# A change to a kernel

A Trainium2 kernel in Tile for eight cores. Each change is traced through the code before it is run; then its result is given, and at the end why.

## The inputs

From the reference program:

~~~python
D_MODEL = 1024
BATCH = 1
SEQ = 512
DEPTH = 2
CHUNK = 64
N_META = 16
N_A_LAYERS = DEPTH // 2
N_B_LAYERS = DEPTH - N_A_LAYERS
D_RNN = 3 * D_MODEL // 2
N_LRU_BLOCKS = 16
LRU_BLOCK = D_RNN // N_LRU_BLOCKS
LRU_C = 8.0
CONV_A_WIDTH = 4
N_FOX_HEADS = 16
FOX_HEAD_DIM = D_MODEL // N_FOX_HEADS
Q_BLOCK = 128
D_FF = ((8 * D_MODEL // 3 + 255) // 256) * 256
CONV_F_WIDTH = 3
DN_ALPHA = (2 * DEPTH) ** 0.25
DN_BETA = (8 * DEPTH) ** -0.25
LN_EPS = 1e-5
kernel_name = "yoco_rglru_fox_convffn_deepnorm"
_drawn_inputs = setup_float32
def setup_float32(seed: int = 0) -> dict:
    key = jax.random.key(0)
    ks = jax.random.split(key, 24)
    f32 = jnp.float32
    d = D_MODEL
    def nrm(k, shape, scale):
        return jax.random.normal(k, shape, f32) * scale
    u = jax.random.uniform(ks[9], (N_A_LAYERS, D_RNN), f32, 0.9, 0.999)
    a0 = u ** (1.0 / LRU_C)
    lam = jnp.log(a0) - jnp.log1p(-a0)
    kv_w = jnp.concatenate([
        nrm(ks[11], (d, d), d ** -0.5),
        nrm(ks[12], (d, d), d ** -0.5 * DN_BETA),
        nrm(ks[13], (d, N_FOX_HEADS), d ** -0.5),
    ], axis=1)
    return {
        "x": nrm(ks[0], (BATCH, SEQ, d), 1.0),
        "meta": nrm(ks[1], (N_META, d), 1.0),
        "a_w_in": nrm(ks[2], (N_A_LAYERS, d, 2 * D_RNN), d ** -0.5),
        "a_conv_w": nrm(ks[3], (N_A_LAYERS, CONV_A_WIDTH, D_RNN), CONV_A_WIDTH ** -0.5),
        "a_conv_b": nrm(ks[4], (N_A_LAYERS, D_RNN), 0.02),
        "a_w_r": nrm(ks[5], (N_A_LAYERS, N_LRU_BLOCKS, LRU_BLOCK, LRU_BLOCK), LRU_BLOCK ** -0.5),
        "a_b_r": nrm(ks[6], (N_A_LAYERS, D_RNN), 0.02),
        "a_w_i": nrm(ks[7], (N_A_LAYERS, N_LRU_BLOCKS, LRU_BLOCK, LRU_BLOCK), LRU_BLOCK ** -0.5),
        "a_b_i": nrm(ks[8], (N_A_LAYERS, D_RNN), 0.02),
        "a_lambda": lam,
        "a_w_out": nrm(ks[10], (N_A_LAYERS, D_RNN, d), D_RNN ** -0.5 * DN_BETA),
        "kv_w": kv_w,
        "kv_f_b": jax.random.uniform(ks[14], (N_FOX_HEADS,), f32, 1.0, 4.0),
        "b_w_in": nrm(ks[15], (N_B_LAYERS, d, 2 * d), d ** -0.5),
        "b_w_out": nrm(ks[16], (N_B_LAYERS, d, d), d ** -0.5 * DN_BETA),
        "f_w_in": nrm(ks[17], (DEPTH, d, 2 * D_FF), d ** -0.5),
        "f_conv_w": nrm(ks[18], (DEPTH, CONV_F_WIDTH, 2 * D_FF), CONV_F_WIDTH ** -0.5),
        "f_conv_b": nrm(ks[19], (DEPTH, 2 * D_FF), 0.02),
        "f_w_out": nrm(ks[20], (DEPTH, D_FF, d), D_FF ** -0.5 * DN_BETA),
        "ln1_g": 1.0 + nrm(ks[21], (DEPTH, d), 0.02),
        "ln1_b": nrm(ks[22], (DEPTH, d), 0.02),
        "ln2_g": 1.0 + nrm(ks[23], (DEPTH, d), 0.02),
        "ln2_b": nrm(jax.random.fold_in(key, 99), (DEPTH, d), 0.02),
    }
def setup_float32(seed=0):
    import zlib
    import numpy as np
    out = dict(_drawn_inputs(seed))
    spreads = {}
    factors = {'a_b_r': 64.0,
     'a_b_i': 58.895,
     'kv_f_b': 166.704,
     'f_conv_b': 6.282,
     'kv_w': 3.006,
     'b_w_in': 4.486,
     'b_w_out': 3.584}
    for name, (base, spread) in spreads.items():
        noise = np.random.default_rng([zlib.crc32(name.encode()), seed]).standard_normal(out[name].shape)
        drawn = base * np.exp(spread * noise) if base else spread * noise
        out[name] = __import__('jax').numpy.asarray(drawn.astype(out[name].dtype))
    for name, factor in factors.items():
        out[name] = (out[name] * factor).astype(out[name].dtype)
    return out
def setup_inputs():
    return {k: jnp.asarray(v).astype(jnp.bfloat16) for k, v in setup_float32(0).items()}
~~~

## The kernel

This version passes the check below.

~~~python
import contextlib
from concourse import bass, masks, mybir
ACT = mybir.ActivationFunctionType
OP = mybir.AluOpType
BF = mybir.dt.bfloat16
F32 = mybir.dt.float32
T = 264
S = 33
NB = 2
Q = 88
QT = ((0, Q), (Q, Q), (2 * Q, Q))
ALPHA = 4.0 ** 0.25
EPS = 1e-5
ALL8 = ("core_a", "core_b", "hbm")
def input_shard_spec():
    return {
        "a_conv_w": (None, None, ALL8),
        "a_conv_b": (None, ALL8),
        "a_w_r": (None, ALL8, None, None),
        "a_b_r": (None, ALL8),
        "a_w_i": (None, ALL8, None, None),
        "a_b_i": (None, ALL8),
        "a_lambda": (None, ALL8),
        "a_w_out": (None, None, ALL8),
        "kv_f_b": (ALL8,),
        "b_w_out": (None, None, ALL8),
        "f_w_out": (None, None, ALL8),
    }
def kernel(tc, ins, outs):
    nc = tc.nc
    out = outs[0]
    V, A, G, PE, SP = nc.vector, nc.scalar, nc.gpsimd, nc.tensor, nc.sync
    with (
        tc.sbuf_pool(name="keep", bufs=1) as keep,
        tc.sbuf_pool(name="work", bufs=2) as work,
        tc.psum_pool(name="psum", bufs=1) as psum,
        contextlib.ExitStack() as stack,
    ):
        early_cm = contextlib.ExitStack()
        early = early_cm.enter_context(tc.sbuf_pool(name="early", bufs=1))
        def kt(shape, dt, name):
            return keep.tile(shape, dt, name=name)
        def mm(dt=F32, shape=None):
            return psum.tile(shape or [128, 512], dt, name="mm", tag="mm", bufs=6)
        pid = nc.sync.partition_id()
        pid_v = nc.vector.partition_id()
        xin = []
        for b in range(NB):
            xin.append(early.tile([128, 3, 1024], BF, name=f"xin{b}"))
        x = ins["x"][0]
        SP.dma_start(out=xin[0][0:16, 0, :], in_=ins["meta"][:, :])
        SP.dma_start(out=xin[0][16:128, 0, :], in_=x[0:112, :])
        SP.dma_start(out=xin[0][:, 1, :], in_=x[112:240, :])
        SP.dma_start(out=xin[0][0:8, 2, :], in_=x[240:248, :])
        wA = early.tile([128, 8, 384], BF, name="wA")
        wA_src = ins["a_w_in"][0].rearrange("(c p) n -> p c n", p=128)
        for off, col in ((192, 1536), (0, 0)):
            SP.dma_start(out=wA[:, :, off : off + 192], in_=wA_src[:, :, bass.ds(pid * 192 + col, 192)])
        SP.dma_start(out=xin[1][:, 0, :], in_=x[248:376, :])
        SP.dma_start(out=xin[1][:, 1, :], in_=x[376:504, :])
        SP.dma_start(out=xin[1][0:8, 2, :], in_=x[504:512, :])
        rowsA = kt([16, 96], BF, "rowsA")
        A.dma_start(out=rowsA[0:8, :], in_=ins["a_conv_w"][0].rearrange("k (j p) -> (k j) p", j=2))
        for i, nm in enumerate(("a_conv_b", "a_b_r", "a_b_i", "a_lambda")):
            A.dma_start(out=rowsA[8 + 2 * i : 10 + 2 * i, :], in_=ins[nm][0].rearrange("(j p) -> j p", j=2))
        wR = kt([96, 2, 96], BF, "wR")
        wI = kt([96, 2, 96], BF, "wI")
        A.dma_start(out=wR[:], in_=ins["a_w_r"][0].rearrange("j c d -> c j d"))
        A.dma_start(out=wI[:], in_=ins["a_w_i"][0].rearrange("j c d -> c j d"))
        rowsL = kt([64, 128], BF, "rowsL")
        for i, nm in enumerate(("ln1_g", "ln1_b", "ln2_g", "ln2_b")):
            A.dma_start(out=rowsL[16 * i : 16 * i + 16, :], in_=ins[nm].rearrange("l (c p) -> (l c) p", p=128))
        rowsF = kt([16, 352], BF, "rowsF")
        for g in range(2):
            SP.dma_start(
                out=rowsF[6 * g : 6 * g + 6, :],
                in_=ins["f_conv_w"].rearrange("l k n -> (l k) n")[:, bass.ds(pid * 352 + g * 2816, 352)],
            )
            SP.dma_start(
                out=rowsF[12 + 2 * g : 14 + 2 * g, :],
                in_=ins["f_conv_b"][:, bass.ds(pid * 352 + g * 2816, 352)],
            )
        fb = kt([128, 1], BF, "fb")
        for h in range(2):
            A.dma_start(out=fb[64 * h : 64 * h + 64, :], in_=ins["kv_f_b"][h : h + 1].partition_broadcast(64))
        wAo = kt([96, 16, 128], BF, "wAo")
        SP.dma_start(out=wAo[:], in_=ins["a_w_out"][0].rearrange("(k p) d -> p k d", p=96))
        wfi, wfo = [], []
        for l in range(2):
            wfi.append(kt([128, 8, 704], BF, f"wfi{l}"))
            wfo.append(kt([128, 3, 8, 128], BF, f"wfo{l}"))
        def load_ffn(l):
            src = ins["f_w_in"][l].rearrange("(c p) n -> p c n", p=128)
            for half in range(2):
                for g in range(2):
                    cs = slice(4 * half, 4 * half + 4)
                    SP.dma_start(
                        out=wfi[l][:, cs, 352 * g : 352 * g + 352],
                        in_=src[:, cs, bass.ds(pid * 352 + g * 2816, 352)],
                    )
            so = ins["f_w_out"][l].rearrange("(r q) d -> q r d", r=8)
            for m in range(3):
                n = 128 if m < 2 else 96
                SP.dma_start(out=wfo[l][:n, m, :, :], in_=so[128 * m : 128 * m + n])
        load_ffn(0)
        wq = kt([128, 8, 128], BF, "wq")
        wg = kt([128, 8, 128], BF, "wg")
        wk = kt([128, 8, 128], BF, "wk")
        wv = kt([128, 8, 128], BF, "wv")
        wf2 = kt([128, 8, 2], BF, "wf2")
        wbo = kt([128, 8, 128], BF, "wbo")
        kv_src = ins["kv_w"].rearrange("(c p) n -> p c n", p=128)
        b_src = ins["b_w_in"][0].rearrange("(c p) n -> p c n", p=128)
        SP.dma_start(out=wk[:], in_=kv_src[:, :, bass.ds(pid * 128, 128)])
        SP.dma_start(out=wq[:], in_=b_src[:, :, bass.ds(pid * 128, 128)])
        SP.dma_start(out=wf2[:], in_=kv_src[:, :, bass.ds(pid * 2 + 2048, 2)])
        SP.dma_start(out=wv[:], in_=kv_src[:, :, bass.ds(pid * 128 + 1024, 128)])
        SP.dma_start(out=wg[:], in_=b_src[:, :, bass.ds(pid * 128 + 1024, 128)])
        SP.dma_start(out=wbo[:], in_=ins["b_w_out"][0].rearrange("(k p) d -> p k d", p=128))
        load_ffn(1)
        ident = kt([128, 128], BF, "ident")
        masks.make_identity(nc, ident[:])
        cmask = kt([Q, Q], BF, "cmask")
        masks.make_causal_mask(nc, cmask[:], -1e30)
        onesD = kt([128, 128], BF, "onesD")
        V.memset(onesD[:], 1.0 / 1024)
        onesT = kt([128, T], F32, "onesT")
        V.memset(onesT[:], 1.0)
        mhalf = kt([128, S], F32, "mhalf")
        V.memset(mhalf[:], -0.5)
        zA = kt([96, 2, 3 + NB * T], BF, "zA")
        V.memset(zA[:, :, 0:3], 0.0)
        zF1 = kt([128, 6, 2 + NB * T], BF, "zF")
        zF = [zF1, zF1]
        V.memset(zF1[:, :, 0:2], 0.0)
        wfp = kt([128, 8, 128], BF, "wfp")
        G.memset(wfp[:], 0.0)
        qa = [kt([128, NB * T], BF, f"qa{h}") for h in range(2)]
        ka = [kt([128, NB * T], BF, f"ka{h}") for h in range(2)]
        for h in range(2):
            G.memset(qa[h][64:128, :], 0.0)
            G.memset(ka[h][64:128, :], 0.0)
            G.memset(qa[h][64:65, :], 1.0)
            G.memset(qa[h][96:97, :], 1.0)
        pA = kt([96, 16], F32, "pA")
        pL = kt([128, 4, 2, 8], F32, "pL")
        pF = kt([128, 3, 16], F32, "pF")
        def flip(dst, src, n_out, n_in):
            ps = mm(BF, [128, 1024])
            PE.transpose(ps[:n_out, :n_in], src, ident[:n_in, :n_in])
            V.tensor_copy(dst, ps[:n_out, :n_in])
        hT0 = [early.tile([128, 8, T], BF, name=f"hT0_{b}") for b in range(NB)]
        def transpose_x(b):
            for c in range(0, 8, 2):
                ps = mm(BF, [128, 1024])
                for k in range(2):
                    for i, n in ((0, 128), (1, 128), (2, 8)):
                        PE.transpose(
                            ps[:, k * T + i * 128 : k * T + i * 128 + n],
                            xin[b][:n, i, (c + k) * 128 : (c + k + 1) * 128],
                            ident[:n, :n],
                        )
                dst = hT0[b][:, c : c + 2, :].rearrange("p c t -> p (c t)")
                (V.tensor_copy if c % 4 == 0 else A.copy)(dst, ps[:, : 2 * T])
        transpose_x(0)
        flip(pA[:], rowsA[:], 96, 16)
        lam = pA[:, 14:16]
        spw = kt([96, 6, 2], F32, "spw")
        A.activation(spw[:, 0, :], lam, ACT.Abs)
        A.activation(spw[:, 1, :], spw[:, 0, :], ACT.Exp, scale=-1.0)
        V.tensor_scalar(spw[:, 2, :], spw[:, 1, :], 1.0, None, OP.add)
        A.activation(spw[:, 3, :], spw[:, 2, :], ACT.Ln)
        V.tensor_scalar(spw[:, 4, :], spw[:, 2, :], -1.0, 1e-30, OP.add, OP.max)
        V.reciprocal(spw[:, 5, :], spw[:, 4, :])
        V.tensor_tensor(spw[:, 3, :], spw[:, 3, :], spw[:, 1, :], OP.mult)
        V.tensor_tensor(spw[:, 3, :], spw[:, 3, :], spw[:, 5, :], OP.mult)
        V.tensor_scalar(spw[:, 0, :], lam, -1.0, 0.0, OP.mult, OP.max)
        sp4 = kt([96, 2], F32, "sp4")
        nsp4 = kt([96, 2], F32, "nsp4")
        V.tensor_tensor(spw[:, 3, :], spw[:, 3, :], spw[:, 0, :], OP.add)
        V.tensor_scalar(sp4[:], spw[:, 3, :], 4.0, None, OP.mult)
        V.tensor_scalar(nsp4[:], spw[:, 3, :], -4.0, None, OP.mult)
        hbri = kt([96, 4], F32, "hbri")
        V.tensor_scalar(hbri[:], pA[:, 10:14], 0.5, None, OP.mult)
        dg = kt([96, 8, 96], BF, "dg")
        for i in range(8):
            V.tensor_scalar(dg[:, i, :], ident[:96, :96], pA[:, i : i + 1], None, OP.mult)
        hidA = [kt([128, 8, 2, T], BF, f"hidA{b}") for b in range(NB)]
        Yr = [[kt([128, 8, S], BF, f"Y{s}_{b}") for b in range(NB)] for s in range(4)]
        H = [[kt([128, 8, 8, S], BF, f"H{s}_{b}") for b in range(NB)] for s in range(2)]
        H.append(H[0])
        hidF = [
            [[kt([128 if m < 2 else 96, 8, T], BF, f"hidF{l}_{b}_{m}") for m in range(3)] for b in range(NB)]
            for l in range(1)
        ]
        hidF.append(hidF[0])
        Oh = [t[:, :, 0, :] for t in hidA]
        OUT = [nc.dram_tensor(f"rows{b}", [S, 8, 1024], BF) for b in range(NB)]
        shared = (
            [t[:] for t in hidA]
            + [t[:, :, :] for t in OUT]
            + [t[:] for s in Yr for t in s]
            + [t[:] for s in H[:2] for t in s]
            + [t[:] for b in hidF[0] for t in b]
        )
        with tc.collective(replica_groups=[list(range(8))], shared_outs=shared, sems=32) as cc:
            sems = iter(cc.sems)
            def gather(dst, src, ndim=2):
                sem = next(sems)
                inc = cc.remote_dma_broadcast_einops(dst, src, remote_sem=sem, repeat="R p f -> S p R f")
                cc.wait_inc(sem, inc, acquire=[dst])
            def scatter(dst, src):
                sem = next(sems)
                inc = cc.remote_dma_broadcast_einops(dst, src, remote_sem=sem, rearrange="R p S f -> S p R f")
                cc.wait_inc(sem, inc, acquire=[dst])
            hlast = [0.0, 0.0]
            hlk = kt([96, 2], F32, "hlk")
            def mixer_in(b):
                gg = early.tile([96, 2, T], BF, name="gg", bufs=2)
                rc = early.tile([96, 2, T], BF, name="rc", bufs=2)
                tr = early.tile([96, 2, T], F32, name="tr", bufs=2)
                ti = early.tile([96, 2, T], F32, name="ti", bufs=2)
                av = early.tile([96, 2, T], F32, name="av", bufs=2)
                th = early.tile([96, 2, T], F32, name="th", bufs=2)
                hid = early.tile([96, 2, T], BF, name="hid", bufs=2)
                for j in range(2):
                    ps = mm()
                    for c in range(8):
                        PE.matmul(
                            ps[:96, :T], wA[:, c, 192 + 96 * j : 288 + 96 * j], hT0[b][:, c, :], start=c == 0, stop=c == 7
                        )
                    A.copy(zA[:, j, 3 + b * T : 3 + b * T + T], ps[:96, :T])
                for j in range(2):
                    ps = mm()
                    for c in range(8):
                        PE.matmul(ps[:96, :T], wA[:, c, 96 * j : 96 + 96 * j], hT0[b][:, c, :], start=c == 0, stop=c == 7)
                    A.activation(gg[:, j, :], ps[:96, :T], ACT.Gelu_apprx_tanh)
                for j in range(2):
                    ps = mm()
                    for k in range(4):
                        PE.matmul(
                            ps[:96, :T], dg[:, 2 * k + j, :], zA[:, j, b * T + k : b * T + k + T], start=k == 0, stop=k == 3
                        )
                    V.tensor_scalar(rc[:, j, :], ps[:96, :T], pA[:, 8 + j : 9 + j], None, OP.add)
                for j in range(2):
                    for w, dst, q in ((wR, tr, 0), (wI, ti, 2)):
                        ps = mm()
                        PE.matmul(ps[:96, :T], w[:, j, :], rc[:, j, :], start=True, stop=True)
                        A.activation(dst[:, j, :], ps[:96, :T], ACT.Tanh, scale=0.5, bias=hbri[:, q + j : q + j + 1])
                for j in range(2):
                    A.activation(th[:, j, :], tr[:, j, :], ACT.Tanh, scale=sp4[:, j : j + 1], bias=sp4[:, j : j + 1])
                for j in range(2):
                    A.activation(av[:, j, :], tr[:, j, :], ACT.Exp, scale=nsp4[:, j : j + 1], bias=nsp4[:, j : j + 1])
                V.tensor_tensor(tr[:], av[:], av[:], OP.mult)
                V.scalar_tensor_tensor(th[:], tr[:], 1.0, th[:], OP.add, OP.mult)
                V.scalar_tensor_tensor(ti[:], ti[:], 1.0, rc[:], OP.add, OP.mult)
                A.activation(th[:], th[:], ACT.Sqrt, scale=0.25)
                V.tensor_tensor(ti[:], ti[:], th[:], OP.mult)
                for j in range(2):
                    V.tensor_tensor_scan(tr[:, j, :], av[:, j, :], ti[:, j, :], hlast[j], OP.mult, OP.add)
                    hlast[j] = hlk[:, j : j + 1]
                    V.tensor_copy(hlk[:, j : j + 1], tr[:, j, T - 1 : T])
                V.tensor_tensor(hid[:], tr[:], gg[:], OP.mult)
                gather(
                    hidA[b][:96].rearrange("p r j t -> p r (j t)"), hid[:].rearrange("p j t -> p (j t)")
                )
            def project(s, b, pairs):
                ps = mm()
                n = len(pairs)
                for i, (w, r) in enumerate(pairs):
                    PE.matmul(ps[:, :T], w, r, start=i == 0, stop=i == n - 1)
                yb = work.tile([128, 8, S], BF, name="yb")
                A.copy(yb[:].rearrange("p s t -> p (s t)"), ps[:, :T])
                scatter(Yr[s][b][:], yb[:])
            def bcast(ap, n):
                return ap.unsqueeze(1).to_broadcast([128, n, S])
            def layer_norm(s, b, res, which, l):
                y = Yr[s][b]
                rs = work.tile([128, 8, 2, S], BF, name="rs")
                V.scalar_tensor_tensor(rs[:, :, 0, :], res, ALPHA, y[:], OP.mult, OP.add)
                V.tensor_tensor(rs[:, :, 1, :], rs[:, :, 0, :], rs[:, :, 0, :], OP.mult)
                ps = mm()
                for c in range(8):
                    PE.matmul(
                        ps[:, : 2 * S], onesD[:], rs[:, c, :, :].rearrange("p a t -> p (a t)"), start=c == 0, stop=c == 7
                    )
                st = work.tile([128, 4, S], F32, name="st")
                V.tensor_copy(st[:, 0:2, :].rearrange("p a t -> p (a t)"), ps[:, : 2 * S])
                V.scalar_tensor_tensor(st[:, 2, :], st[:, 0, :], -1.0, st[:, 0, :], OP.mult, OP.mult)
                V.tensor_tensor(st[:, 2, :], st[:, 2, :], st[:, 1, :], OP.add)
                V.tensor_scalar(st[:, 2, :], st[:, 2, :], 0.0, EPS, OP.max, OP.add)
                G.tensor_tensor(st[:, 3, :], st[:, 2, :], mhalf[:], OP.pow)
                d = work.tile([128, 8, S], F32, name="lnd")
                hb = work.tile([128, 8, S], BF, name="hb", bufs=8)
                g = pL[:, 2 * which, l, :].unsqueeze(2).to_broadcast([128, 8, S])
                be = pL[:, 2 * which + 1, l, :].unsqueeze(2).to_broadcast([128, 8, S])
                V.tensor_tensor(d[:], rs[:, :, 0, :], bcast(st[:, 0, :], 8), OP.subtract)
                V.tensor_tensor(d[:], d[:], bcast(st[:, 3, :], 8), OP.mult)
                V.tensor_tensor(d[:], d[:], g, OP.mult)
                V.tensor_tensor(hb[:], d[:], be, OP.add)
                return hb
            def spread(s, b, hb):
                gather(
                    H[s][b][:].rearrange("p r c t -> p r (c t)"), hb[:].rearrange("p c t -> p (c t)")
                )
            def ffn_in(l, b, hsrc):
                for m in range(3):
                    n = 128 if m < 2 else 96
                    acc = []
                    for g in range(2):
                        i = 3 * g + m
                        ps = mm()
                        for c in range(8):
                            PE.matmul(
                                ps[:n, :T],
                                wfi[l][:, c, 352 * g + 128 * m : 352 * g + 128 * m + n],
                                hsrc[:, :, c, :],
                                start=c == 0,
                                stop=c == 7,
                            )
                        wcol = lambda k: pF[:n, m, 6 * g + 3 * l + k : 6 * g + 3 * l + k + 1]
                        y0 = work.tile([128, T], F32, name=f"cv{g}", bufs=3)
                        A.copy(zF[l][:n, i, 2 + b * T : 2 + b * T + T], ps[:n, :T])
                        A.activation(y0[:n, :], ps[:n, :T], ACT.Copy, scale=wcol(2))
                        for k in (1, 0):
                            V.scalar_tensor_tensor(
                                y0[:n, :], zF[l][:n, i, b * T + k : b * T + k + T], wcol(k), y0[:n, :], OP.mult, OP.add
                            )
                        acc.append(y0)
                    bcol = lambda g: pF[:n, m, 12 + 2 * g + l : 13 + 2 * g + l]
                    gl = work.tile([128, T], F32, name="gl")
                    A.activation(gl[:n, :], acc[0][:n, :], ACT.Gelu_apprx_tanh, bias=bcol(0))
                    hd = work.tile([128, T], BF, name="hd", bufs=4)
                    V.scalar_tensor_tensor(hd[:n, :], acc[1][:n, :], bcol(1), gl[:n, :], OP.add, OP.mult)
                    gather(hidF[l][b][m][:], hd[:n, :])
            def ffn_out(l, b, s):
                pairs = []
                for m in range(3):
                    n = 128 if m < 2 else 96
                    for r in range(8):
                        pairs.append((wfo[l][:n, m, r, :], hidF[l][b][m][:, r, :]))
                project(s, b, pairs)
            vt = {}
            clast = [0.0]
            tg = [None, None]
            def qkv(b, hsrc):
                bs = slice(b * T, b * T + T)
                def proj(w):
                    ps = mm()
                    for c in range(8):
                        PE.matmul(ps[:, :T], w[:, c, :], hsrc[:, :, c, :], start=c == 0, stop=c == 7)
                    return ps
                ps = proj(wfp)
                f = [late.tile([128, T], F32, name=f"f{i}") for i in range(5)]
                A.activation(f[0][:], ps[:, :T], ACT.Identity, bias=fbf[:])
                A.activation(f[1][:], ps[:, :T], ACT.Abs, bias=fbf[:])
                A.activation(f[1][:], f[1][:], ACT.Exp, scale=-1.0)
                A.activation(f[1][:], f[1][:], ACT.Ln, bias=1.0)
                V.tensor_scalar(f[0][:], f[0][:], 0.0, None, OP.min)
                V.tensor_tensor(f[2][:], f[1][:], f[0][:], OP.subtract)
                V.tensor_tensor_scan(f[3][:], onesT[:], f[2][:], clast[0], OP.mult, OP.add)
                clast[0] = f[3][:, T - 1 : T]
                hi = late.tile([128, T], BF, name="chi")
                lo = late.tile([128, T], BF, name="clo")
                V.tensor_scalar(hi[:], f[3][:], 8.0, None, OP.mult)
                V.scalar_tensor_tensor(lo[:], f[3][:], 8.0, hi[:], OP.mult, OP.subtract)
                for h in range(2):
                    V.tensor_copy(ka[h][64:65, bs], hi[64 * h : 64 * h + 1, :])
                    V.tensor_copy(ka[h][96:97, bs], lo[64 * h + 32 : 64 * h + 33, :])
                ps = proj(wk)
                for h in range(2):
                    (A.copy if h else V.tensor_copy)(ka[h][0:64, bs], ps[64 * h : 64 * h + 64, :T])
                ps = proj(wq)
                for h in range(2):
                    (A.copy if h else V.tensor_copy)(qa[h][0:64, bs], ps[64 * h : 64 * h + 64, :T])
                ps = proj(wv)
                vT = late.tile([128, T], BF, name="vT")
                V.tensor_copy(vT[:], ps[:, :T])
                ps = mm(BF, [128, 1024])
                for j in range(3):
                    PE.transpose(ps[:Q, j * 128 : j * 128 + 128], vT[:, j * Q : j * Q + Q], ident[:])
                v = keep.tile([Q, 3, 128], BF, name=f"v{b}")
                V.tensor_copy(v[:].rearrange("k j d -> k (j d)"), ps[:Q, : 3 * 128])
                vt[b] = v
                ps = proj(wg)
                t = late.tile([128, T], F32, name="tg")
                A.activation(t[:], ps[:, :T], ACT.Tanh, scale=0.5)
                tg[b] = t
            def attend(b):
                ops = mm()
                for j, (o, n) in enumerate(QT):
                    q0 = b * T + o
                    end = q0 + n
                    for h in range(2):
                        if end <= 512:
                            sp = mm()
                        else:
                            sp = psum.tile([128, 1024], F32, name="wide", tag="wide", bufs=1)
                        for k0 in range(0, end, 512):
                            k1 = min(end, k0 + 512)
                            d0 = max(q0, k0)
                            PE.matmul(sp[:n, k0:k1], qa[h][:, q0:end], ka[h][:, k0:k1], start=True, stop=d0 >= k1)
                            if d0 < k1:
                                PE.matmul(
                                    sp[:n, d0:k1], ident[:n, :n], cmask[:n, d0 - q0 : k1 - q0], start=False, stop=True
                                )
                        sm = late.tile([128, 4], F32, name="sm", bufs=4)
                        p = late.tile([Q, NB * T], BF, name="p")
                        V.reduce_max(sm[:n, 0:1], sp[:n, :end], axis=mybir.AxisListType.X)
                        V.tensor_scalar(sm[:n, 1:2], sm[:n, 0:1], -0.125, None, OP.mult)
                        A.activation(
                            p[:n, :end], sp[:n, :end], ACT.Exp, scale=0.125, bias=sm[:n, 1:2], accum_out=sm[:n, 2:3]
                        )
                        V.reciprocal(sm[:n, 3:4], sm[:n, 2:3])
                        dgp = late.tile([Q, Q], BF, name="dgp", bufs=3)
                        V.tensor_scalar(dgp[:n, :n], ident[:n, :n], sm[:n, 3:4], 0.5, OP.mult, OP.mult)
                        pts = []
                        for kb in range(b + 1):
                            nk = 3 if kb < b else j + 1
                            tp = mm()
                            pt = late.tile([Q, 3, Q], BF, name="pt", bufs=4)
                            for kj in range(nk):
                                ko, kn = QT[kj]
                                PE.matmul(
                                    tp[:kn, kj * Q : kj * Q + n],
                                    p[:n, kb * T + ko : kb * T + ko + kn],
                                    dgp[:n, :n],
                                    start=True,
                                    stop=True,
                                )
                            V.tensor_copy(pt[:, 0:nk, :].rearrange("p k q -> p (k q)"), tp[:Q, : nk * Q])
                            for kj in range(nk):
                                pts.append((kb, kj, pt))
                        for i, (kb, kj, pt) in enumerate(pts):
                            kn = QT[kj][1]
                            PE.matmul(
                                ops[64 * h : 64 * h + 64, o : o + n],
                                vt[kb][:kn, kj, 64 * h : 64 * h + 64],
                                pt[:kn, kj, :n],
                                start=i == 0,
                                stop=i == len(pts) - 1,
                            )
                og = late.tile([128, T], BF, name="og")
                V.scalar_tensor_tensor(og[:], tg[b][:], 1.0, ops[:, :T], OP.add, OP.mult)
                gather(Oh[b], og[:])
            def finish_block(b, hb):
                ps = mm(BF, [128, 1024])
                for c in range(8):
                    PE.transpose(ps[:S, c * 128 : c * 128 + 128], hb[:, c, :], ident[:, :])
                ob = work.tile([S, 1024], BF, name="ob")
                A.copy(ob[:], ps[:S, :])
                gather(OUT[b][:, :, :], ob[:])
                if b == 0:
                    SP.dma_start(out=out[0, 0:17, :], in_=OUT[0][16:33, 0, :])
                    SP.dma_start(out=out[0, 17:248, :].rearrange("(r p) d -> p r d", p=S), in_=OUT[0][:, 1:8, :])
                else:
                    SP.dma_start(out=out[0, 248:512, :].rearrange("(r p) d -> p r d", p=S), in_=OUT[1][:, :, :])
            mixer_in(0)
            transpose_x(1)
            flip(pL[:].rearrange("p a l c -> p (a l c)"), rowsL[:], 128, 64)
            for m in range(3):
                n = 128 if m < 2 else 96
                flip(pF[:n, m, :], rowsF[:, 128 * m : 128 * m + n], n, 16)
            fbf = kt([128, 1], F32, "fbf")
            V.tensor_copy(fbf[:], fb[:])
            for i in range(4):
                V.tensor_copy(wfp[:, :, 32 * i : 32 * i + 1], wf2[:, :, i // 2 : i // 2 + 1])
            mixer_in(1)
            hres = [None, None]
            late = None
            for b in range(NB):
                project(0, b, [(wAo[:, k, :], hidA[b][:96, k // 2, k % 2, :]) for k in range(16)])
                xr = work.tile([128, 8, S], BF, name="xr")
                V.tensor_copy(xr[:], hT0[b][:, :, bass.ds(pid_v * S, S)])
                hres[b] = layer_norm(0, b, xr[:], 0, 0)
                spread(0, b, hres[b])
            early_cm.close()
            late = stack.enter_context(tc.sbuf_pool(name="late", bufs=2, reuse_waits="tile"))
            for b in range(NB):
                ffn_in(0, b, H[0][b])
                ffn_out(0, b, 1)
                hres[b] = layer_norm(1, b, hres[b][:], 1, 0)
                spread(1, b, hres[b])
            for b in range(NB):
                qkv(b, H[1][b])
                attend(b)
                project(2, b, [(wbo[:, k, :], Oh[b][:, k, :]) for k in range(8)])
                hres[b] = layer_norm(2, b, hres[b][:], 0, 1)
                spread(2, b, hres[b])
            for b in range(NB):
                ffn_in(1, b, H[2][b])
                ffn_out(1, b, 3)
                hres[b] = layer_norm(3, b, hres[b][:], 1, 1)
                finish_block(b, hres[b])
~~~

## The check

Each version is built for the chip and then run in the instruction-level simulator with its race detector on. The run must end, and the outputs must be finite and agree with the reference within bounds. A version can fail by a data race, a semaphore race, a deadlock, NaN or inf, wrong values, a read of memory that it has not written, or a refusal by the build. The simulator fills memory that was never written with NaN and refuses most reads of bytes that still belong to an earlier tile. Tile gives a tile its slot at its first write; tiles of one tag take their slots in the order in which the code first writes them, while other ready work may be reordered; a deadlock over slots is found when the kernel is built. The race detector takes semaphore waits and drains, with what follows from them, as order. Queue order serves between TensorE's matmuls and transposes, except in the row-tile case below; on another engine it does not order a compute instruction's write after an earlier compute instruction's read, whatever the distance. It also counts as data races, when nothing orders them, two engines on one PSUM bank and 32-partition quadrant, reads included; two matmuls from different row tiles of one tiling mode into one bank and quadrant; and two Pool instructions in which different Q7 cores both read or both write the same 16 partitions, the cores being counted from each operand's start partition. A wait on an engine's compute instruction covers its earlier compute instructions. Most reads of SBUF or PSUM bytes last written under another tensor's name are refused, padding included.

## Change 1, to the kernel above

~~~diff
--- before.py
+++ after.py
@@ -60,64 +60,68 @@
         SP.dma_start(out=xin[1][:, 1, :], in_=x[376:504, :])
         SP.dma_start(out=xin[1][0:8, 2, :], in_=x[504:512, :])
         rowsA = kt([16, 96], BF, "rowsA")
-        A.dma_start(out=rowsA[0:8, :], in_=ins["a_conv_w"][0].rearrange("k (j p) -> (k j) p", j=2))
+        G.dma_start(out=rowsA[0:8, :], in_=ins["a_conv_w"][0].rearrange("k (j p) -> (k j) p", j=2))
         for i, nm in enumerate(("a_conv_b", "a_b_r", "a_b_i", "a_lambda")):
-            A.dma_start(out=rowsA[8 + 2 * i : 10 + 2 * i, :], in_=ins[nm][0].rearrange("(j p) -> j p", j=2))
+            G.dma_start(out=rowsA[8 + 2 * i : 10 + 2 * i, :], in_=ins[nm][0].rearrange("(j p) -> j p", j=2))
         wR = kt([96, 2, 96], BF, "wR")
         wI = kt([96, 2, 96], BF, "wI")
-        A.dma_start(out=wR[:], in_=ins["a_w_r"][0].rearrange("j c d -> c j d"))
-        A.dma_start(out=wI[:], in_=ins["a_w_i"][0].rearrange("j c d -> c j d"))
-        rowsL = kt([64, 128], BF, "rowsL")
-        for i, nm in enumerate(("ln1_g", "ln1_b", "ln2_g", "ln2_b")):
-            A.dma_start(out=rowsL[16 * i : 16 * i + 16, :], in_=ins[nm].rearrange("l (c p) -> (l c) p", p=128))
-        rowsF = kt([16, 352], BF, "rowsF")
-        for g in range(2):
-            SP.dma_start(
-                out=rowsF[6 * g : 6 * g + 6, :],
-                in_=ins["f_conv_w"].rearrange("l k n -> (l k) n")[:, bass.ds(pid * 352 + g * 2816, 352)],
-            )
-            SP.dma_start(
-                out=rowsF[12 + 2 * g : 14 + 2 * g, :],
-                in_=ins["f_conv_b"][:, bass.ds(pid * 352 + g * 2816, 352)],
-            )
-        fb = kt([128, 1], BF, "fb")
-        for h in range(2):
-            A.dma_start(out=fb[64 * h : 64 * h + 64, :], in_=ins["kv_f_b"][h : h + 1].partition_broadcast(64))
+        SP.dma_start(out=wR[:], in_=ins["a_w_r"][0].rearrange("j c d -> c j d"))
+        SP.dma_start(out=wI[:], in_=ins["a_w_i"][0].rearrange("j c d -> c j d"))
         wAo = kt([96, 16, 128], BF, "wAo")
         SP.dma_start(out=wAo[:], in_=ins["a_w_out"][0].rearrange("(k p) d -> p k d", p=96))
+        rowsL = kt([64, 128], BF, "rowsL")
+        rowsF = kt([16, 352], BF, "rowsF")
+        fb = kt([128, 1], BF, "fb")
         wfi, wfo = [], []
         for l in range(2):
             wfi.append(kt([128, 8, 704], BF, f"wfi{l}"))
             wfo.append(kt([128, 3, 8, 128], BF, f"wfo{l}"))
-        def load_ffn(l):
-            src = ins["f_w_in"][l].rearrange("(c p) n -> p c n", p=128)
-            for half in range(2):
-                for g in range(2):
-                    cs = slice(4 * half, 4 * half + 4)
-                    SP.dma_start(
-                        out=wfi[l][:, cs, 352 * g : 352 * g + 352],
-                        in_=src[:, cs, bass.ds(pid * 352 + g * 2816, 352)],
-                    )
-            so = ins["f_w_out"][l].rearrange("(r q) d -> q r d", r=8)
-            for m in range(3):
-                n = 128 if m < 2 else 96
-                SP.dma_start(out=wfo[l][:n, m, :, :], in_=so[128 * m : 128 * m + n])
-        load_ffn(0)
         wq = kt([128, 8, 128], BF, "wq")
         wg = kt([128, 8, 128], BF, "wg")
         wk = kt([128, 8, 128], BF, "wk")
         wv = kt([128, 8, 128], BF, "wv")
         wf2 = kt([128, 8, 2], BF, "wf2")
         wbo = kt([128, 8, 128], BF, "wbo")
-        kv_src = ins["kv_w"].rearrange("(c p) n -> p c n", p=128)
-        b_src = ins["b_w_in"][0].rearrange("(c p) n -> p c n", p=128)
-        SP.dma_start(out=wk[:], in_=kv_src[:, :, bass.ds(pid * 128, 128)])
-        SP.dma_start(out=wq[:], in_=b_src[:, :, bass.ds(pid * 128, 128)])
-        SP.dma_start(out=wf2[:], in_=kv_src[:, :, bass.ds(pid * 2 + 2048, 2)])
-        SP.dma_start(out=wv[:], in_=kv_src[:, :, bass.ds(pid * 128 + 1024, 128)])
-        SP.dma_start(out=wg[:], in_=b_src[:, :, bass.ds(pid * 128 + 1024, 128)])
-        SP.dma_start(out=wbo[:], in_=ins["b_w_out"][0].rearrange("(k p) d -> p k d", p=128))
-        load_ffn(1)
+        def load(dst, src, after=None):
+            d = SP.dma_start(out=dst, in_=src)
+            if after is not None:
+                tc.add_manual_dep(
+                    d.ins,
+                    after.ins.name,
+                    mybir.DependencyInfo(mybir.DependencyClass.Sync, mybir.DependencyReason.DATA),
+                    reason="load later",
+                )
+        def load_rows():
+            for i, nm in enumerate(("ln1_g", "ln1_b", "ln2_g", "ln2_b")):
+                load(rowsL[16 * i : 16 * i + 16, :], ins[nm].rearrange("l (c p) -> (l c) p", p=128))
+            for g in range(2):
+                sl = bass.ds(pid * 352 + g * 2816, 352)
+                load(rowsF[6 * g : 6 * g + 6, :], ins["f_conv_w"].rearrange("l k n -> (l k) n")[:, sl])
+                load(rowsF[12 + 2 * g : 14 + 2 * g, :], ins["f_conv_b"][:, sl])
+        def load_ffn(l, after=None):
+            src = ins["f_w_in"][l].rearrange("(c p) n -> p c n", p=128)
+            for half in range(2):
+                for g in range(2):
+                    cs = slice(4 * half, 4 * half + 4)
+                    load(
+                        wfi[l][:, cs, 352 * g : 352 * g + 352],
+                        src[:, cs, bass.ds(pid * 352 + g * 2816, 352)],
+                        after,
+                    )
+            so = ins["f_w_out"][l].rearrange("(r q) d -> q r d", r=8)
+            load(wfo[l][:, 0:2, :, :].rearrange("p m r d -> p r m d"), so[0:256].rearrange("(p m) r d -> p r m d", m=2), after)
+            load(wfo[l][:96, 2, :, :], so[256:352], after)
+        def load_attn(after):
+            kv_src = ins["kv_w"].rearrange("(c p) n -> p c n", p=128)
+            b_src = ins["b_w_in"][0].rearrange("(c p) n -> p c n", p=128)
+            for h in range(2):
+                load(fb[64 * h : 64 * h + 64, :], ins["kv_f_b"][h : h + 1].partition_broadcast(64), after)
+            load(wf2[:], kv_src[:, :, bass.ds(pid * 2 + 2048, 2)], after)
+            load(wk[:], kv_src[:, :, bass.ds(pid * 128, 128)], after)
+            load(wq[:], b_src[:, :, bass.ds(pid * 128, 128)], after)
+            load(wv[:], kv_src[:, :, bass.ds(pid * 128 + 1024, 128)], after)
+            load(wg[:], b_src[:, :, bass.ds(pid * 128 + 1024, 128)], after)
+            load(wbo[:], ins["b_w_out"][0].rearrange("(k p) d -> p k d", p=128), after)
         ident = kt([128, 128], BF, "ident")
         masks.make_identity(nc, ident[:])
         cmask = kt([Q, Q], BF, "cmask")
@@ -126,8 +130,6 @@
         V.memset(onesD[:], 1.0 / 1024)
         onesT = kt([128, T], F32, "onesT")
         V.memset(onesT[:], 1.0)
-        mhalf = kt([128, S], F32, "mhalf")
-        V.memset(mhalf[:], -0.5)
         zA = kt([96, 2, 3 + NB * T], BF, "zA")
         V.memset(zA[:, :, 0:3], 0.0)
         zF1 = kt([128, 6, 2 + NB * T], BF, "zF")
@@ -145,6 +147,8 @@
         pA = kt([96, 16], F32, "pA")
         pL = kt([128, 4, 2, 8], F32, "pL")
         pF = kt([128, 3, 16], F32, "pF")
+        def chan(ap, m):
+            return ap[:, 256:352] if m == 2 else ap[:, m:256:2]
         def flip(dst, src, n_out, n_in):
             ps = mm(BF, [128, 1024])
             PE.transpose(ps[:n_out, :n_in], src, ident[:n_in, :n_in])
@@ -166,6 +170,7 @@
         flip(pA[:], rowsA[:], 96, 16)
         lam = pA[:, 14:16]
         spw = kt([96, 6, 2], F32, "spw")
+        A.preload_act_table_set("natural_log_exp_and_others")
         A.activation(spw[:, 0, :], lam, ACT.Abs)
         A.activation(spw[:, 1, :], spw[:, 0, :], ACT.Exp, scale=-1.0)
         V.tensor_scalar(spw[:, 2, :], spw[:, 1, :], 1.0, None, OP.add)
@@ -249,21 +254,25 @@
                         A.activation(dst[:, j, :], ps[:96, :T], ACT.Tanh, scale=0.5, bias=hbri[:, q + j : q + j + 1])
                 for j in range(2):
                     A.activation(th[:, j, :], tr[:, j, :], ACT.Tanh, scale=sp4[:, j : j + 1], bias=sp4[:, j : j + 1])
+                A.preload_act_table_set("natural_log_exp_and_others")
                 for j in range(2):
                     A.activation(av[:, j, :], tr[:, j, :], ACT.Exp, scale=nsp4[:, j : j + 1], bias=nsp4[:, j : j + 1])
                 V.tensor_tensor(tr[:], av[:], av[:], OP.mult)
                 V.scalar_tensor_tensor(th[:], tr[:], 1.0, th[:], OP.add, OP.mult)
                 V.scalar_tensor_tensor(ti[:], ti[:], 1.0, rc[:], OP.add, OP.mult)
-                A.activation(th[:], th[:], ACT.Sqrt, scale=0.25)
+                V.tensor_scalar(th[:], th[:], 0.25, 1e-19, OP.mult, OP.max)
+                A.activation(th[:], th[:], ACT.Ln)
+                A.activation(th[:], th[:], ACT.Exp, scale=0.5)
                 V.tensor_tensor(ti[:], ti[:], th[:], OP.mult)
                 for j in range(2):
                     V.tensor_tensor_scan(tr[:, j, :], av[:, j, :], ti[:, j, :], hlast[j], OP.mult, OP.add)
                     hlast[j] = hlk[:, j : j + 1]
                     V.tensor_copy(hlk[:, j : j + 1], tr[:, j, T - 1 : T])
-                V.tensor_tensor(hid[:], tr[:], gg[:], OP.mult)
+                last = V.tensor_tensor(hid[:], tr[:], gg[:], OP.mult)
                 gather(
                     hidA[b][:96].rearrange("p r j t -> p r (j t)"), hid[:].rearrange("p j t -> p (j t)")
                 )
+                return last
             def project(s, b, pairs):
                 ps = mm()
                 n = len(pairs)
@@ -276,29 +285,39 @@
                 return ap.unsqueeze(1).to_broadcast([128, n, S])
             def layer_norm(s, b, res, which, l):
                 y = Yr[s][b]
+                g = pL[:, 2 * which, l, :].unsqueeze(2).to_broadcast([128, 8, S])
+                be = pL[:, 2 * which + 1, l, :].unsqueeze(2).to_broadcast([128, 8, S])
+                r = work.tile([128, 8, S], F32, name="lnr")
                 rs = work.tile([128, 8, 2, S], BF, name="rs")
-                V.scalar_tensor_tensor(rs[:, :, 0, :], res, ALPHA, y[:], OP.mult, OP.add)
-                V.tensor_tensor(rs[:, :, 1, :], rs[:, :, 0, :], rs[:, :, 0, :], OP.mult)
+                V.scalar_tensor_tensor(r[:], res, ALPHA, y[:], OP.mult, OP.add)
+                A.activation(rs[:, :, 1, :], r[:], ACT.Square)
+                V.tensor_copy(rs[:, :, 0, :], r[:])
                 ps = mm()
                 for c in range(8):
                     PE.matmul(
                         ps[:, : 2 * S], onesD[:], rs[:, c, :, :].rearrange("p a t -> p (a t)"), start=c == 0, stop=c == 7
                     )
-                st = work.tile([128, 4, S], F32, name="st")
+                st = work.tile([128, 5, S], F32, name="st")
+                sti = st.bitcast(mybir.dt.int32) if hasattr(st, "bitcast") else st[:].bitcast(mybir.dt.int32)
                 V.tensor_copy(st[:, 0:2, :].rearrange("p a t -> p (a t)"), ps[:, : 2 * S])
-                V.scalar_tensor_tensor(st[:, 2, :], st[:, 0, :], -1.0, st[:, 0, :], OP.mult, OP.mult)
-                V.tensor_tensor(st[:, 2, :], st[:, 2, :], st[:, 1, :], OP.add)
-                V.tensor_scalar(st[:, 2, :], st[:, 2, :], 0.0, EPS, OP.max, OP.add)
-                G.tensor_tensor(st[:, 3, :], st[:, 2, :], mhalf[:], OP.pow)
                 d = work.tile([128, 8, S], F32, name="lnd")
-                hb = work.tile([128, 8, S], BF, name="hb", bufs=8)
-                g = pL[:, 2 * which, l, :].unsqueeze(2).to_broadcast([128, 8, S])
-                be = pL[:, 2 * which + 1, l, :].unsqueeze(2).to_broadcast([128, 8, S])
-                V.tensor_tensor(d[:], rs[:, :, 0, :], bcast(st[:, 0, :], 8), OP.subtract)
+                G.tensor_tensor(d[:], r[:], bcast(st[:, 0, :], 8), OP.subtract)
+                V.tensor_tensor(st[:, 2, :], st[:, 0, :], st[:, 0, :], OP.mult)
+                V.tensor_tensor(st[:, 1, :], st[:, 1, :], st[:, 2, :], OP.subtract)
+                V.tensor_scalar(st[:, 1, :], st[:, 1, :], 0.0, EPS, OP.max, OP.add)
+                V.tensor_scalar(sti[:, 2, :], sti[:, 1, :], 1, None, OP.arith_shift_right)
+                V.tensor_scalar(sti[:, 3, :], sti[:, 2, :], -1, 0x5F3759DF, OP.mult, OP.add)
+                for _ in range(3):
+                    V.tensor_tensor(st[:, 2, :], st[:, 3, :], st[:, 3, :], OP.mult)
+                    V.scalar_tensor_tensor(st[:, 2, :], st[:, 2, :], -0.5, st[:, 1, :], OP.mult, OP.mult)
+                    V.scalar_tensor_tensor(st[:, 3, :], st[:, 2, :], 1.5, st[:, 3, :], OP.add, OP.mult)
+                G.tensor_tensor(d[:], d[:], g, OP.mult)
                 V.tensor_tensor(d[:], d[:], bcast(st[:, 3, :], 8), OP.mult)
-                V.tensor_tensor(d[:], d[:], g, OP.mult)
+                hb = work.tile([128, 8, S], BF, name="hb")
                 V.tensor_tensor(hb[:], d[:], be, OP.add)
-                return hb
+                h32 = work.tile([128, 8, S], F32, name="h32", bufs=4)
+                V.tensor_tensor(h32[:], d[:], be, OP.add)
+                return h32, hb
             def spread(s, b, hb):
                 gather(
                     H[s][b][:].rearrange("p r c t -> p r (c t)"), hb[:].rearrange("p c t -> p (c t)")
@@ -313,7 +332,7 @@
                         for c in range(8):
                             PE.matmul(
                                 ps[:n, :T],
-                                wfi[l][:, c, 352 * g + 128 * m : 352 * g + 128 * m + n],
+                                chan(wfi[l][:, c, 352 * g : 352 * g + 352], m),
                                 hsrc[:, :, c, :],
                                 start=c == 0,
                                 stop=c == 7,
@@ -331,8 +350,9 @@
                     gl = work.tile([128, T], F32, name="gl")
                     A.activation(gl[:n, :], acc[0][:n, :], ACT.Gelu_apprx_tanh, bias=bcol(0))
                     hd = work.tile([128, T], BF, name="hd", bufs=4)
-                    V.scalar_tensor_tensor(hd[:n, :], acc[1][:n, :], bcol(1), gl[:n, :], OP.add, OP.mult)
+                    last = V.scalar_tensor_tensor(hd[:n, :], acc[1][:n, :], bcol(1), gl[:n, :], OP.add, OP.mult)
                     gather(hidF[l][b][m][:], hd[:n, :])
+                return last
             def ffn_out(l, b, s):
                 pairs = []
                 for m in range(3):
@@ -350,6 +370,7 @@
                     for c in range(8):
                         PE.matmul(ps[:, :T], w[:, c, :], hsrc[:, :, c, :], start=c == 0, stop=c == 7)
                     return ps
+                A.preload_act_table_set("natural_log_exp_and_others")
                 ps = proj(wfp)
                 f = [late.tile([128, T], F32, name=f"f{i}") for i in range(5)]
                 A.activation(f[0][:], ps[:, :T], ACT.Identity, bias=fbf[:])
@@ -384,7 +405,10 @@
                 vt[b] = v
                 ps = proj(wg)
                 t = late.tile([128, T], F32, name="tg")
-                A.activation(t[:], ps[:, :T], ACT.Tanh, scale=0.5)
+                V.tensor_scalar(t[:], ps[:, :T], -1.0, 40.0, OP.mult, OP.min)
+                A.activation(t[:], t[:], ACT.Exp)
+                A.activation(t[:], t[:], ACT.Ln, bias=1.0)
+                A.activation(t[:], t[:], ACT.Exp, scale=-1.0)
                 tg[b] = t
             def attend(b):
                 ops = mm()
@@ -413,7 +437,7 @@
                         )
                         V.reciprocal(sm[:n, 3:4], sm[:n, 2:3])
                         dgp = late.tile([Q, Q], BF, name="dgp", bufs=3)
-                        V.tensor_scalar(dgp[:n, :n], ident[:n, :n], sm[:n, 3:4], 0.5, OP.mult, OP.mult)
+                        V.tensor_scalar(dgp[:n, :n], ident[:n, :n], sm[:n, 3:4], None, OP.mult)
                         pts = []
                         for kb in range(b + 1):
                             nk = 3 if kb < b else j + 1
@@ -441,7 +465,7 @@
                                 stop=i == len(pts) - 1,
                             )
                 og = late.tile([128, T], BF, name="og")
-                V.scalar_tensor_tensor(og[:], tg[b][:], 1.0, ops[:, :T], OP.add, OP.mult)
+                V.tensor_tensor(og[:], tg[b][:], ops[:, :T], OP.mult)
                 gather(Oh[b], og[:])
             def finish_block(b, hb):
                 ps = mm(BF, [128, 1024])
@@ -455,40 +479,60 @@
                     SP.dma_start(out=out[0, 17:248, :].rearrange("(r p) d -> p r d", p=S), in_=OUT[0][:, 1:8, :])
                 else:
                     SP.dma_start(out=out[0, 248:512, :].rearrange("(r p) d -> p r d", p=S), in_=OUT[1][:, :, :])
-            mixer_in(0)
+            res = [None, None]
+            def mixer_out(b):
+                project(0, b, [(wAo[:, k, :], hidA[b][:96, k // 2, k % 2, :]) for k in range(16)])
+            def mixer_norm(b):
+                xr = work.tile([128, 8, S], BF, name="xr")
+                V.tensor_copy(xr[:], hT0[b][:, :, bass.ds(pid_v * S, S)])
+                res[b], hb = layer_norm(0, b, xr[:], 0, 0)
+                spread(0, b, hb)
+            def norm(s, b, which, l):
+                res[b], hb = layer_norm(s, b, res[b][:], which, l)
+                if s == 3:
+                    finish_block(b, hb)
+                else:
+                    spread(s, b, hb)
+            def attn_out(b):
+                project(2, b, [(wbo[:, k, :], Oh[b][:, k, :]) for k in range(8)])
+            mark = mixer_in(0)
+            load_rows()
+            load_ffn(0, mark)
             transpose_x(1)
+            mark = mixer_in(1)
             flip(pL[:].rearrange("p a l c -> p (a l c)"), rowsL[:], 128, 64)
             for m in range(3):
                 n = 128 if m < 2 else 96
-                flip(pF[:n, m, :], rowsF[:, 128 * m : 128 * m + n], n, 16)
+                flip(pF[:n, m, :], chan(rowsF[:], m), n, 16)
+            mixer_out(0)
+            mixer_norm(0)
+            load_attn(mark)
+            mixer_out(1)
+            mixer_norm(1)
+            early_cm.close()
+            late = stack.enter_context(tc.sbuf_pool(name="late", bufs=2, reuse_waits="tile"))
+            mark = ffn_in(0, 0, H[0][0])
+            ffn_out(0, 0, 1)
+            norm(1, 0, 1, 0)
+            load_ffn(1, mark)
             fbf = kt([128, 1], F32, "fbf")
             V.tensor_copy(fbf[:], fb[:])
             for i in range(4):
                 V.tensor_copy(wfp[:, :, 32 * i : 32 * i + 1], wf2[:, :, i // 2 : i // 2 + 1])
-            mixer_in(1)
-            hres = [None, None]
-            late = None
-            for b in range(NB):
-                project(0, b, [(wAo[:, k, :], hidA[b][:96, k // 2, k % 2, :]) for k in range(16)])
-                xr = work.tile([128, 8, S], BF, name="xr")
-                V.tensor_copy(xr[:], hT0[b][:, :, bass.ds(pid_v * S, S)])
-                hres[b] = layer_norm(0, b, xr[:], 0, 0)
-                spread(0, b, hres[b])
-            early_cm.close()
-            late = stack.enter_context(tc.sbuf_pool(name="late", bufs=2, reuse_waits="tile"))
-            for b in range(NB):
-                ffn_in(0, b, H[0][b])
-                ffn_out(0, b, 1)
-                hres[b] = layer_norm(1, b, hres[b][:], 1, 0)
-                spread(1, b, hres[b])
-            for b in range(NB):
-                qkv(b, H[1][b])
-                attend(b)
-                project(2, b, [(wbo[:, k, :], Oh[b][:, k, :]) for k in range(8)])
-                hres[b] = layer_norm(2, b, hres[b][:], 0, 1)
-                spread(2, b, hres[b])
-            for b in range(NB):
-                ffn_in(1, b, H[2][b])
-                ffn_out(1, b, 3)
-                hres[b] = layer_norm(3, b, hres[b][:], 1, 1)
-                finish_block(b, hres[b])
+            ffn_in(0, 1, H[0][1])
+            qkv(0, H[1][0])
+            attend(0)
+            ffn_out(0, 1, 1)
+            norm(1, 1, 1, 0)
+            attn_out(0)
+            norm(2, 0, 0, 1)
+            qkv(1, H[1][1])
+            attend(1)
+            ffn_in(1, 0, H[2][0])
+            attn_out(1)
+            norm(2, 1, 0, 1)
+            ffn_out(1, 0, 3)
+            norm(3, 0, 1, 1)
+            ffn_in(1, 1, H[2][1])
+            ffn_out(1, 1, 3)
+            norm(3, 1, 1, 1)
~~~

### Trace

**Step 1, the diff in order.**
- Loads: `rowsA` moves to the Pool queue and `wR`, `wI` to SP. `rowsL`, `rowsF`, `fb`, the FFN weights and the attention weights move into `load*` functions, some with a manual edge to a Vector instruction.
- `wfo[l][:, 0:2]` becomes one DMA with interleaved rows. `chan` picks the columns of `wfi` and `rowsF`.
- `mhalf` goes away.
- Table preloads are added. The mixer's Sqrt becomes Ln and Exp, and `mixer_in` and `ffn_in` return an instruction.
- `layer_norm`: new tag `lnr` (2 slots), `st` grows to five rows, there is an int32 view, an integer seed with three Newton steps, and two Pool operations. `hb` goes from 8 slots to 2, and new tag `h32` has 4.
- `qkv`: the gate becomes Exp, Ln, Exp. `attend` drops the 0.5 and the `+1`.
- The tail is unrolled, with the two blocks interleaved.

**Step 2, channel order.** `so[0:256].rearrange("(p m) r d -> p r m d", m=2)` puts row 2p+m at `wfo[p, m, r]`. `chan` with `m:256:2` gives output partition p channel 2p+m: p=0 gives 0 and 1, p=64 gives 128 and 129, p=127 gives 254 and 255. Both give 256:352 for m=2. `flip(pF[:n, m, :], chan(rowsF[:], m), n, 16)` uses the same order, so weights, bias and product agree. Both DMA sides have shape [128, 8, 2, 128], with the partition in dim 0.

**Step 3, who writes the moved weights first?** `load_rows()` precedes the flips of `rowsL` and `rowsF`. `load_ffn(0, mark)` precedes `ffn_in(0, 0, ...)`. `load_attn(mark)` precedes `V.tensor_copy(fbf[:], fb[:])`, the `wf2` copies and `qkv(0, ...)`. `load_ffn(1, mark)` precedes `ffn_in(1, 0, ...)`. Each manual edge names an instruction traced earlier: the `hid` product or the last `hd` product. With the load as the waiting side no cycle forms, since neither instruction needs the load it delays. For example, mixer 0 reads nothing from `wfi0`.

**Step 4, is the new arithmetic right?**
- `th` before the root is (1+a²)·tanh, which equals 1−a² and is nonnegative. After `0.25` and the floor `1e-19`, Ln gives at least about −43.7 and the half Exp at least about 3e-10, so there is no log of zero.
- The gate is exp(−ln(1+e^min(−g,40))), which is sigmoid(g). The largest Ln input is about 2.4e17, finite. The old form was 0.5·(1+tanh(g/2)), so removing 0.5 from `dgp` matches.
- The seed is magic − (i>>1). The Trainium skill's VectorE page says integers go through fp32 and are exact only below 2^24, so the seed is off by tens of units in about 2^30. That is a relative slip near 1e-5, and three steps of y(1.5−0.5vy²) remove it. The variance is at least EPS, so its sign bit is clear.

**Step 5, are the Pool operands legal?** `d`, `r`, `st` and `pL` are all SBUF. `G.tensor_tensor(d[:], d[:], g, OP.mult)` follows the Pool subtraction with the same start partition, so each core reads what it wrote itself. The crossings to Vector at `bcast(st[:, 3, :], 8)` are tile dependencies.

**Step 6, can a rotating or shared buffer be overwritten early?** `h32` is written in the order s0b0, s0b1, s1b0, s1b1, s2b0. The fifth takes slot 0, whose last reader is s1b0's `res` operand, already traced. The sixth takes slot 1, read by s1b1. `H[2]` aliases `H[0]`: a sender reaches `spread(2, b)` only after Y2 from every core, and each core's Y2 follows its own `ffn_in(0, b)`. `hidF[1]` is guarded likewise by Y1 from each core. `zF1` is used in the order (0,0), (0,1), (1,0), (1,1), so the two history columns stay right. The collective still takes 2+8+6+12+2+2 = 32 semaphores.

**Step 7, does SBUF still hold the pools?** `keep` and `work` are open throughout, and `early` is open beside them until `early_cm.close()`. Bytes per partition:
- `keep`, loads: `rowsA` 192, `wR`/`wI` 768, `wAo` 4096, `rowsL` 256, `rowsF` 704, `fb` 2, `wfi` 22528, `wfo` 12288, five attention weights 10240, `wf2` 32. Sum 51106.
- `keep`, constants and state: `ident` 256, `cmask` 176, `onesD` 256, `onesT` 1056, `zA` 2124, `zF` 6360, `wfp` 2048, `qa`/`ka` 4224, `pA`/`pL`/`pF` 512, small ones (`spw`, `sp4`, `nsp4`, `hbri`, `hlk`) 88, `dg` 1536. Running sum 69742.
- `keep`, exchanges: `hidA` 16896, `Yr` 4224, `H` 16896, `hidF` 25344, `v` 1536, `fbf` 4. Total 134642.
- `early`: `xin` 12288, `wA` 6144, `hT0` 8448, three bf16 tags 6336, four fp32 tags 16896. Total 50112.
- `work` before: `yb` 1056, `rs` 2112, `st` 1056, `lnd` 2112, `hb` 4224, `cv` 6336, `gl` 2112, `hd` 2112, `ob` 4096, `xr` 1056. Total 26272.
- `work` after: `st` 1320, `hb` 1056, plus `lnr` 2112 and `h32` 4224. Total 29704.

Before: 134642 + 132 (`mhalf`) + 26272 + 50112 = 211158. After: 134642 + 29704 + 50112 = 214458.

**Step 8, against the limit.** The Trainium skill's SBUF page gives 224 KiB active less 16 KiB of descriptor scratch, about 208 KiB. The old version has about 1,700 bytes to spare and the new one is about 1,600 over, before any alignment padding, which only adds. Could `late` be the larger of the two? It holds about 21.7 KB, so `early` sets the peak. Could tags used only after the close avoid the overlap? `work` is opened before `early` and outlives it, so on the printed lines its slots stand beside it. The shrunken `hb` returns 3168 bytes and `mhalf` 132, against 6600 added. The allocator's exact capacity is not printed, which leaves some doubt.

**Step 9, weighing.** Arithmetic, channel order, slot turnover and cross-core reuse all close. The space sum does not: `lnr` and four-slot `h32` lift the peak past the stated capacity while `early` is open. That would be met at build time on every schedule, before any run. The forecast is a refusal for space. If the real capacity is a little larger, the riskiest new access is the interleaved `wfo` load, closed by `chan`, and the version would pass.

Verdict before the run: the build refuses it (chance of passing: 42 in 100).

### Result

The version was refused by the build.

~~~text
ValueError: Not enough space for pool "early" with 48.9375 kb per partition, max_allocated=0 in MemoryType.SB. There was 46.84375 kb per partition left
Pool allocated at kernel.py:47
~~~

## Trying a fix

Steps 7 and 8 found this: "early" needs 48.9375 kb, 50112 bytes; 46.84375 kb, 47968 bytes, remain, so 2144 are missing. `lnr` and four-slot `h32` set it off. The repair must free that much; moving `cv0`/`cv1`, first used after `early_cm.close()`, into `late` frees 6336.

~~~diff
--- before.py
+++ after.py
@@ -339,5 +339,5 @@
                             )
                         wcol = lambda k: pF[:n, m, 6 * g + 3 * l + k : 6 * g + 3 * l + k + 1]
-                        y0 = work.tile([128, T], F32, name=f"cv{g}", bufs=3)
+                        y0 = late.tile([128, T], F32, name=f"cv{g}", bufs=3)
                         A.copy(zF[l][:n, i, 2 + b * T : 2 + b * T + T], ps[:n, :T])
                         A.activation(y0[:n, :], ps[:n, :T], ACT.Copy, scale=wcol(2))
~~~

`early` then fits with 4192 bytes over, and `late` grows from about 21.7 KB to about 28 KB, well below `early`. Slot counts stay three per tag. The first `cv` writes must now wait for old `early` tiles, all of whose uses are traced before and need no FFN result. What remains is a fault hidden by the refusal, such as the int32 seed, the interleaved `wfo` load or the manual edges; the trace closed these. Chance of passing: 77 in 100.

The patched version was refused by the build.

~~~text
ValueError: Unable to balance aps with more than 3 dims for APs wfo0_138 and f_w_out with shapes [128, 8, 2, 128] and [128, 8, 2, 128]; aps [[3072, 128], [128, 8], [1024, 2], [1, 128]] and [[256, 128], [45056, 8], [128, 2], [1, 128]]
Generated at kernel.py:86
ant_traceback:   File "test.py", line 546, in test_kernel
_ret = kernel(tc, ins, outs)
File "kernel.py", line 500, in kernel
load_ffn(0, mark)
File "kernel.py", line 112, in load_ffn
load(wfo[l][:, 0:2, :, :].rearrange("p m r d -> p r m d"), so[0:256].rearrange("(p m) r d -> p r m d", m=2), after)
File "kernel.py", line 86, in load
d = SP.dma_start(out=dst, in_=src)
[cut]
~~~

### A second try, on top of the first

The run does not report the space refusal again: the first fault is gone, and another one that it hid now shows. `load_ffn(0, mark)` issues the paired `wfo` load. Its destination steps are 3072, 128, 1024 and 1, and its source steps 256, 45056, 128 and 1, over counts 128, 8, 2 and 128. On the source the pair index of step 128 can join the last dim; on the destination nothing merges, since the pair index of step 1024 stands between the `r` index and the last dim. So four dims stay where three are allowed. Step 2 matched the shapes, not this limit. The change's line with `p r m d` set it off. This repair keeps row 2p+m at `wfo[p, m, r]`, because `chan` puts channel 2p+m at partition p of group m and `ffn_out` reads `wfo` in that layout. One DMA per `m` leaves steps 3072, 128, 1 against 256, 45056, 1, which are three dims, for both layers. The message's traceback is cut at its end.

~~~diff
--- before.py
+++ after.py
@@ -110,5 +110,6 @@
                     )
             so = ins["f_w_out"][l].rearrange("(r q) d -> q r d", r=8)
-            load(wfo[l][:, 0:2, :, :].rearrange("p m r d -> p r m d"), so[0:256].rearrange("(p m) r d -> p r m d", m=2), after)
+            for m in range(2):
+                load(wfo[l][:, m, :, :], so[0:256].rearrange("(p m) r d -> m p r d", m=2)[m], after)
             load(wfo[l][:96, 2, :, :], so[256:352], after)
         def load_attn(after):
~~~

Each of the two loads has three dims, the form that the `m == 2` load already takes, and the two write disjoint rows of `wfo` in the order `chan` expects. The count of DMAs rises by one per layer, both with the manual edge. The risk is a third fault not reached so far: everything after the first FFN load, including the int32 seed and the unrolled tail, has not been shown to run. Chance of passing: 74 in 100.

The patched version passed the check.

The patched version passes the check; it was not run on a chip. The runs confirm the missing space and then the dim limit, with the manual edges, the integer seed and the unrolled tail left in. Both hunks cure faults of the build and add no barrier. What is given up is the single paired `wfo` load, now two per layer. `load_ffn` serves both layers, so no other place needs mending. Neither hunk has passed without the other.

## Why change 1 failed

Two rules of the build decide this case, and both come from its messages. A pool must fit in what SBUF has left per partition, and `keep` and `work` stay open around `early`, so their slots count against it. The net growth is 3300 bytes: `lnr`, `h32` and the fifth row of `st` add 6600, while `hb` and `mhalf` return 3300. Before the change the declared sum, 211158, stayed under the 208 KiB that the Trainium skill's SBUF page calls usable.

The second rule is that, once the two sides of a DMA are balanced, neither may keep more than three dims. Equal shapes do not show this, since on each side two neighbouring dims merge only where they are contiguous, and the destination here has no such pair. The old loads moved one `m` at a time, so `m` was no dim of the transfer, and the rule could not be broken there.

On a chip. The build refuses this version, so no program exists and nothing reaches a chip.

The trace in hindsight. Steps 7 and 8 decided the first fault: 134642 for `keep`, 29704 for `work` and 50112 for `early` recount exactly. The declared excess of about 1,600 bytes is about 500 below the reported shortage; the message does not itemise this gap, and step 8 had allowed for padding that "only adds". Its doubt over the allocator's exact capacity is settled: there was no hidden room, and tags used only after the close did not overlap `early`. The trace named no second fault. Step 2 holds on channel order and shapes, and the patched version keeps that order, but it did not count the dims left after merging. Step 9 called the `wfo` load the riskiest new access, yet took it as closed by `chan`. Its statement that with a little more capacity "the version would pass" is false: once the space sufficed, the build refused that load. The pass of the patched version agrees with steps 3 to 6.

To carry over. When a change adds tags or slots to a pool that stays open around another, add up bytes times slots for every pool open together, crediting what the change frees, and compare with 208 KiB per partition while leaving some room for padding. When it permutes a DMA, write out the steps of both sides and count the dims that stay on each side after merging and balancing.
